# A change to a kernel

A Trainium2 kernel in Tile. Each change is traced through the code before it is run; then its result is given, and at the end why.

## The inputs

From the reference program:

~~~python
D_MODEL = 1024
BATCH = 1
SEQ = 256
DEPTH = 2
GRID_W = 64
CTX_LEN = 256
D_MIX = D_MODEL
N_HEADS_MLA = 8
QK_NOPE_DIM = 64
QK_ROPE_DIM = 32
QK_HEAD_DIM = QK_NOPE_DIM + QK_ROPE_DIM
V_HEAD_DIM = 64
Q_LORA_RANK = 384
KV_LORA_RANK = 256
D_ATTN = N_HEADS_MLA * V_HEAD_DIM
D_CONV = D_MIX // 4
CONV_WIDTH = 31
D_POOL = D_MIX // 4
POOL_WINDOWS = (2, 4, 8, 16)
POOL_GROUP_DIM = D_POOL // len(POOL_WINDOWS)
ROPE_THETA = 10000.0
Q_BLOCK = 128
OFF_Q = 0
OFF_KV = OFF_Q + Q_LORA_RANK
OFF_KR = OFF_KV + KV_LORA_RANK
OFF_CONV = OFF_KR + QK_ROPE_DIM
OFF_POOL = OFF_CONV + 2 * D_CONV
D_IN = OFF_POOL + D_POOL
N_GROUPS = 4
EXPERTS_PER_GROUP = 8
N_EXPERTS = N_GROUPS * EXPERTS_PER_GROUP
TOP_K_IN_GROUP = 2
D_EXPERT = D_MODEL // 4
LN_EPS = 1e-5
RMS_EPS = 1e-6
DEEPNORM_ALPHA = (2 * DEPTH) ** 0.25
DEEPNORM_BETA = (8 * DEPTH) ** -0.25
kernel_name = "hymba_mla_conformer_pool_hmoe_diffusion_trunk"
~~~

The reference program's inputs, by name, type and shape:

~~~text
x: float32 [1, 256, 1024]
c: float32 [1, 1024]
ctx: float32 [1, 256, 1024]
c_ctx: float32 [1024]
w_ada: float32 [2, 1024, 6144]
b_ada: float32 [2, 6144]
w_in: float32 [2, 1024, 1440]
g_q: float32 [2, 384]
w_uq: float32 [2, 384, 768]
g_kv: float32 [2, 256]
w_ukv: float32 [2, 256, 1024]
conv_w: float32 [2, 31, 256]
conv_b: float32 [2, 256]
conv_ln_g: float32 [2, 256]
conv_ln_b: float32 [2, 256]
pool_w: float32 [2, 4, 64, 64]
pool_scale: float32 [2, 256]
w_out: float32 [2, 1024, 1024]
ln1_g: float32 [2, 1024]
ln1_b: float32 [2, 1024]
w_router_group: float32 [2, 1024, 4]
b_router_group: float32 [2, 4]
w_router_expert: float32 [2, 1024, 32]
b_router_expert: float32 [2, 32]
w_gate: float32 [2, 32, 1024, 256]
w_up: float32 [2, 32, 1024, 256]
w_down: float32 [2, 32, 256, 1024]
ln2_g: float32 [2, 1024]
ln2_b: float32 [2, 1024]
~~~

## The kernel

This version passes the check below. Parts that the changes do not touch are left out, as marked.

~~~python
import math
from contextlib import ExitStack
import concourse.bass as bass
import concourse.tile as tile
from concourse import mybir
from concourse.bass import ds
from concourse._compat import with_exitstack
FT = mybir.dt.float32
FR = mybir.dt.float32r
BF = mybir.dt.bfloat16
I32 = mybir.dt.int32
AF = mybir.ActivationFunctionType
OP = mybir.AluOpType
AX = mybir.AxisListType
D = 1024
L = 2
# ... lines 17 to 21 left out
ALPHA = (2 * L) ** 0.25
# ... lines 23 to 31 left out
def trunk(ctx: ExitStack, tc: tile.TileContext, a, out, dbg=None, cap=CAP):
    nc = tc.nc
    V, S, G, T = nc.vector, nc.scalar, nc.gpsimd, nc.tensor
    MP = bass.MemoryType.PSUM
    def dump(name, ap):
        if dbg is not None and name in dbg:
            nc.gpsimd.dma_start(dbg[name], ap)
    per = ctx.enter_context(tc.tile_pool(name="per", bufs=1))
# ... lines 40 to 47 left out
        for n, c0 in (("a", 672), ("g", 928), ("p", 1184)):
# ... lines 49 to 65 left out
        for hf in range(2):
            for bb in (1, 0):
                plan.append((("out", l, hf, bb), w[:, 4 * bb:4 * bb + 4, 512 * hf:512 * hf + 512], (4, 512)))
    def expert(nm, l, pick):
        if nm == "wd":
            return [pick(a["w_down"][l]).rearrange("o (p j) c -> p (o j) c", j=2)]
        h = int(nm[1])
        return [pick(a[w][l]).rearrange("o (p j) c -> p (o j) c", j=8)[:, 4 * h:4 * h + 4, :]
                for w in ("w_gate", "w_up")]
# ... lines 75 to 102 left out
        for key in ((0, 3), (0, 4), (0, 5)) if l == 0 else ((1, 4),):
# ... lines 104 to 111 left out
    issued, done_n, live = [0], [0], {}
# ... lines 113 to 116 left out
    def pump():
        while issued[0] < len(plan) and free:
            key, src, shp = plan[issued[0]]
# ... lines 120 to 125 left out
            if callable(src):
                src = src()
# ... lines 128 to 134 left out
    def get(key):
        return live[key][0]
# ... lines 137 to 140 left out
        if not any(t is r for r in retired):
# ... lines 142 to 156 left out
        slot(per.tile([128, 2048], FT, name=f"ring{k}"))
# ... lines 158 to 170 left out
    G.iota(iot, pattern=[[1, 512]], base=1, channel_multiplier=0, allow_small_or_imprecise_dtypes=True)
    tokid = per.tile([128, 4], FT, name="tokid")
    G.iota(tokid, pattern=[[128, 4]], base=1, channel_multiplier=1, allow_small_or_imprecise_dtypes=True)
# ... lines 174 to 183 left out
    V.scalar_tensor_tensor(sg, sg, 1.0, cv, op0=OP.add, op1=OP.mult)
# ... lines 185 to 187 left out
    G.iota(d4, pattern=[[-1, 4]], base=4, channel_multiplier=0, allow_small_or_imprecise_dtypes=True)
    d8 = per.tile([128, 8], FT, name="d8")
    G.iota(d8, pattern=[[-1, 8]], base=8, channel_multiplier=0, allow_small_or_imprecise_dtypes=True)
    caps = per.tile([128, 7], FT, name="caps")
    G.iota(caps, pattern=[[cap, 7]], base=cap, channel_multiplier=0, allow_small_or_imprecise_dtypes=True)
# ... lines 193 to 196 left out
    def big(tag, shape, dt, name):
        return per.tile(shape, dt, tag=tag, name=name)
# ... lines 199 to 207 left out
    SC1, SC2, G1, G2 = 0, 2, 4, 6
    LN1G, LN1B, LN2PG, LN2PB, LN2G, LN2B = 8, 9, 10, 11, 12, 13
# ... lines 210 to 229 left out
        ps = psum()
        ada_mm(l, sec, ps, 0, 4)
        ada_add(l, sec, ps)
    def ada_scales(l, rows, e):
        A = misc[:, 1024:1280]
# ... lines 235 to 238 left out
    def ada_rows(l, rows):
        A = misc[:, 1024:1280]
# ... lines 241 to 243 left out
        V.tensor_tensor(B, B, raw[l, 1], op=OP.add)
# ... lines 245 to 249 left out
        for src in (A, B):
# ... lines 251 to 254 left out
    def row_to_all(dst, src, r, q0, nq):
        v = src.rearrange("(q r) c -> r q c", r=32)[r:r + 1, q0:q0 + nq]
        nc.sync.dma_start(dst.rearrange("p (q c) -> p q c", q=nq), v.to_broadcast([128, nq, 256]))
# ... lines 258 to 262 left out
    def mixing(l, P, norm):
        nq = 4 if l == 0 else 2
        NQ = 128 * nq
        ns = nq // 2
        with ExitStack() as cs:
            sb = cs.enter_context(tc.tile_pool(name=f"A{l}", bufs=1, reuse_waits="tile"))
            pp = cs.enter_context(tc.tile_pool(name=f"PA{l}", bufs=8, space=MP, reuse_waits="tile"))
            def psum():
                return pp.tile([128, 512], FT, tag="p", name="p")
            def t2(dt, n=512):
                return sb.tile([128, n], dt, tag="t2", name="t2", bufs=11)
            def wtile(dt):
                return sb.tile([128, 1024], dt, tag="w", name="w", bufs=4)
# ... lines 276 to 306 left out
            A_, B_ = ada_rows(l, rows)
            cA, cB = ada_channels(A_, B_)
            def tokens_T(s_):
                cols = slice(256 * s_, 256 * s_ + 256)
# ... lines 311 to 373 left out
            def windows(b):
# ... lines 375 to 377 left out
                for lev in range(2 if b == 0 else 4):
                    h = 1 if lev == 0 else 2 ** (lev - 1)
                    s_t = pw_[:, lev % 2, :]
                    if lev == 0:
                        G.tensor_copy(s_t[:, 0:1], s_prev[:, 0:1])
                        G.tensor_tensor(s_t[:, 1:W], s_prev[:, 0:W - 1], s_prev[:, 1:W], op=OP.add)
                        lo_e, hi_e = 1, W
                    else:
                        G.tensor_tensor(s_t[:, lo_e + h:hi_e - h], s_prev[:, lo_e:hi_e - 2 * h],
# ... lines 387 to 389 left out
                    sums.append(s_t)
                mx = mx_[b]
                mxs.append(mx)
                for hh in range(2):
                    src = sums[2 * b + hh]
                    pr = slice(64 * hh, 64 * hh + 64)
                    V.tensor_tensor(mx[pr, :NQ].rearrange("p (s c) -> p s c", c=256),
                                    src[pr, 8:8 + 528].rearrange("p (s c) -> p s c", c=264)[:, :ns, :256],
                                    icnt[pr, b, :][:, None, :].to_broadcast([64, ns, 256]), op=OP.mult)
                V.tensor_tensor(mx[:, :NQ].rearrange("p (s c) -> p s c", c=256),
                                mx[:, :NQ].rearrange("p (s c) -> p s c", c=256),
                                pu[:, 8:8 + 528].rearrange("p (s c) -> p s c", c=264)[:, :ns, :256],
                                op=OP.subtract)
            for b in range(2):
                pq = proj_block(get(("p", l)), b)
                S.activation(pus[b][:, 8:8 + 528].rearrange("p (s c) -> p s c", c=264)[:, :ns, :256],
# ... lines 406 to 409 left out
            def lowrank(nm, toks, width, pss, n0=0, n1=4):
                for n in range(n0, n1):
                    hh, jq = divmod(n, 2)
                    w = get((nm, l, hh))
                    wh, wl = wsplit(w[:, 2 * jq:2 * jq + 2, :], 2 * width)
                    if jq:
                        done((nm, l, hh))
                    for jj in range(2):
                        j = 4 * hh + 2 * jq + jj
                        for k, t in enumerate(toks):
# ... lines 420 to 423 left out
            def rms_T(pss, width, nj, g, dst=None):
                nb = len(pss)
                ss = sb.tile([128, 4], FT, tag="ss", name="ss", bufs=2)
# ... lines 427 to 432 left out
                for k in range(nb):
                    n = t2(FT)
                    V.tensor_scalar(n[:, :width], pss[k][:, :width], ss[:, k:k + 1], None, op0=OP.mult)
                    qn.append(n)
                parts = []
                for jj in range(nj):
# ... lines 439 to 441 left out
                    hi, lo = dst[jj] if dst else (t2(FR), t2(FR))
# ... lines 443 to 446 left out
                    parts.append((hi, lo))
                return parts
            pk_ = lowrank("k", range(4), 288, [psum() for _ in range(4)])
            pq_ = [psum() for _ in range(nq)]
            lowrank("q", range(nq), 384, pq_, 0, 1)
            kr = sb.tile([128, 4, 32], FT, tag="kr", name="kr")
# ... lines 453 to 456 left out
            lowrank("q", range(nq), 384, pq_, 1, 4)
# ... lines 458 to 462 left out
            for y in range(2):
                G.tensor_tensor(tv[:, :, :, y, :], kv_[:, :, :, 1 - y, :], sv[:, :, :, y, :], op=OP.mult)
            G.tensor_tensor(tr[:, 1], kr[:, 0:2, :], cos, op=OP.mult)
            G.tensor_tensor(kr[:, 0:2, :], tr[:, 0], tr[:, 1], op=OP.add)
            G.tensor_copy(kr4, kr[:, :, None, :].to_broadcast([128, 4, 4, 32]))
            mixh, mixl = (blocks(b, 8, 512, FR, "mix") for b in ("b0", "b1"))
            qT = rms_T(pq_, 384, 3, P["gq"], list(zip(mixh, mixl))[:3])
# ... lines 470 to 479 left out
            kt2 = sb.tile([128, 4, 512], FT, tag="kt2", name="kt2")
# ... lines 481 to 483 left out
            w = get(("ukv", l)).rearrange("p j (h c) -> p j h c", h=8)
# ... lines 485 to 490 left out
            for h in range(H):
                rows_ = slice(64, 128) if h % 2 == 0 else slice(0, 64)
# ... lines 493 to 496 left out
            def k_pair(hp):
                ps = psum()
                cols = slice(128 * hp, 128 * hp + 128)
                for j in range(2):
                    for n, (x1, x2) in enumerate(((wkh, kT[j][0]), (wkh, kT[j][1]), (wkl, kT[j][0]))):
                        T.matmul(ps, x1[:, j, cols], x2, start=(j == 0 and n == 0), stop=(j == 1 and n == 2))
                S.activation(KT[2 * hp][0:64, :], ps[0:64, :], AF.Copy)
                V.tensor_copy(KT[2 * hp + 1][64:128, :], ps[64:128, :])
            def q_pair(hp):
                w = get(("uq", l, hp // 2))
                wh, wl = wsplit(w[:, :, 256 * (hp % 2):256 * (hp % 2) + 256], 768)
                for e in range(2):
                    ps = psum()
                    cols = slice(128 * e, 128 * e + 128)
                    for j in range(3):
                        T.matmul(ps[:, :NQ], wh[:, j, cols], qT[j][0][:, :NQ], start=(j == 0), stop=False)
                        T.matmul(ps[:, :NQ], wh[:, j, cols], qT[j][1][:, :NQ], start=False, stop=False)
                        T.matmul(ps[:, :NQ], wl[:, j, cols], qT[j][0][:, :NQ], start=False, stop=(j == 2))
                    V.tensor_tensor(QT[2 * hp + e][:, 0:256], ps[:, 0:256], ropeT[:, e, :], op=OP.mult)
                    if nq == 4:
# ... lines 517 to 529 left out
            cst = sb.tile([128, 4, 6], FT, tag="cst", name="cst")
            cmv = sb.tile([128, 4, 2], FT, tag="cmv", name="cmv")
            crs = sb.tile([128, 4], FT, tag="crs", name="crs")
            cps = []
            for t in range(nq):
# ... lines 535 to 537 left out
                V.bn_stats(cst[:, t, :], ps[:, :256])
                V.bn_aggr(cmv[:, t, :], cst[:, t, :])
                cps.append(ps)
            V.tensor_scalar(crs[:, :nq], cmv[:, :nq, 1], LN_EPS, None, op0=OP.add)
            rsqrt(crs[:, :nq], crs[:, :nq], nq)
            cns = []
            for t in range(nq):
# ... lines 545 to 547 left out
                cns.append(n)
            for b in range(2):
                ps = psum()
                for t in range(nq):
# ... lines 552 to 562 left out
            PS, PN, PT = {}, {}, {}
            sm = sb.tile([128, 8, 3, 4], FT, tag="sm", name="sm")
            def scores(h):
# ... lines 566 to 568 left out
                for t in range(2):
                    ps = psum()
                    T.matmul(ps, QT[h][:, t * 128:(t + 1) * 128], KT[h], start=True, stop=True)
                    PS[h].append(ps)
                if nq == 4:
# ... lines 574 to 577 left out
                    PS[h].append(ps)
                for t in range(2):
                    V.tensor_reduce(sm[:, h, 0, t:t + 1], PS[h][t], op=OP.max, axis=AX.X)
                if nq == 4:
                    V.tensor_reduce(sm[:, h, 0, 2:4], PS[h][2].rearrange("p (t c) -> p t c", t=2),
                                    op=OP.max, axis=AX.X)
                V.tensor_scalar(sm[:, h, 0, :nq], sm[:, h, 0, :nq], -QSCALE, None, op0=OP.mult)
            def softmax(h):
                if h >= H:
                    return
                PN[h] = [t2(FT) for _ in PS[h]]
                for t in range(nq):
                    s_, w_ = (PS[h][t], PN[h][t]) if t < 2 else (
                        PS[h][2][:, (t - 2) * 256:(t - 1) * 256], PN[h][2][:, (t - 2) * 256:(t - 1) * 256])
                    S.activation(w_, s_, AF.Exp, bias=sm[:, h, 0, t:t + 1], scale=QSCALE,
                                 accum_out=sm[:, h, 1, t:t + 1])
                V.reciprocal(sm[:, h, 2, :nq], sm[:, h, 1, :nq])
                for t in range(nq):
                    w_ = PN[h][t] if t < 2 else PN[h][2][:, (t - 2) * 256:(t - 1) * 256]
                    V.tensor_scalar(w_, w_, sm[:, h, 2, t:t + 1], None, op0=OP.mult)
            def p_T(h):
                PT[h] = []
                for c in range(2):
# ... lines 601 to 610 left out
                    PT[h].append(o)
                if nq == 4:
# ... lines 613 to 619 left out
                    PT[h].append(o)
            def pv(h):
# ... lines 622 to 628 left out
                if nq == 4:
# ... lines 630 to 639 left out
            def out_part(hf, bi):
                if bi == 0:
                    ops[hf] = [psum() for _ in range(nq)]
                bb = 1 - bi
                w = get(("out", l, hf, bb))
                parts = [wsplit(w[:, 2 * b2:2 * b2 + 2, :], 1024, V) for b2 in range(2)]
                order = [(b2, t) for b2 in range(2) for t in range(nq)]
                if hf == 1 and bi == 1:
                    order = [(b2, t) for t in range(nq) for b2 in range(2)]
                for b2, t in order:
# ... lines 650 to 656 left out
            def bc_row(src, r, dst=None):
                tl = dst or [t2(FT) for _ in range(2)]
                for hf in range(2):
                    row_to_all(tl[hf], src, r, 2 * hf, 2)
                return tl
            def to_dram(r, nm):
                d = dr.tile([128, 256], FT, tag=nm, name=nm)
# ... lines 664 to 666 left out
            twice = sb.tile([128, 36], FT, tag="twice", name="twice")
            G.tensor_tensor(twice, ident[:, 0:36], ident[:, 64:100], op=OP.add)
            def router(A_, B_):
                cA, cB = ada_channels(A_, B_)
                wb = sb.tile([128, ns, 513], FT, tag="wb", name="wb")
                G.memset(wb, 0.0)
                ps = psum()
                for j in range(8):
                    T.matmul(ps[:36, :ns], P["wr"][:, j, :], cB[:, j, SC2:SC2 + ns], start=(j == 0), stop=(j == 7))
                for s in range(ns):
                    w_ = wb[:, s, 0:512].rearrange("p (j c) -> p j c", j=8)
                    V.tensor_tensor(w_[:, :, :36], P["wr"], cA[:, :, SC2 + s:SC2 + s + 1].to_broadcast([128, 8, 36]), op=OP.mult)
                    wrs.append(w_)
                    V.tensor_tensor(wb[:36, s, 512:513], ps[:36, s:s + 1], P["brb"][:36], op=OP.add)
                    brs.append(wb[:, s, 512:513])
# ... lines 682 to 686 left out
            for h in range(H):
# ... lines 688 to 699 left out
                    pv(h - 1)
                if h == 5:
                    A_, B_ = ada_rows(l, rows)
                    dA = to_dram(A_, "dA")
            cA, cB = router(A_, B_)
            if l:
                for c in ("c0", "c1"):
                    slot(big(c + "b", [128, 2048], FT, "slot"))
                lg_ = [bc_row(a["rpack"][l, :, 2, :], r) for r in (LN2PG, LN2PB)]
                for t in range(nq):
                    for hf in range(2):
                        xs = x[:, t, hf * 512:(hf + 1) * 512]
# ... lines 712 to 717 stand in the diff
                ga = [bc_row(dA, SC2 + s, [kt2[:, 2 * s + k, :] for k in range(2)]) for s in range(ns)]
                be = [bc_row(dB, SC2 + s) for s in range(ns)]
            st = sb.tile([128, 4, 2, 6], FT, tag="st", name="st")
            for hf in range(2):
                cols = slice(hf * 512, (hf + 1) * 512)
                out_part(hf, 1)
                for t in range(nq):
                    o = ops[hf][t] if hf else t2(FT)
                    V.tensor_tensor(o, ops[hf][t], gate[t // 2][hf], op=OP.mult)
                    if l == 0:
                        V.scalar_tensor_tensor(x[:, t, cols], x[:, t, cols], ALPHA, o, op0=OP.mult, op1=OP.add)
                    else:
                        (V if hf else G).tensor_tensor(x[:, t, cols], x[:, t, cols], o, op=OP.add)
                    V.bn_stats(st[:, t, hf, :], x[:, t, cols])
                    if hf:
                        mv = sb.tile([128, 4], FT, tag="mv", name="mv", bufs=4)
                        stats_chain(st[:, t], mv[:, 0:2], mv[:, 2:3], mv[:, 3:4])
# ... lines 735 to 737 left out
            h2h, h2l = (blocks(b, nq, D, FR, "h2") for b in ("c0", "c1"))
            lg = per.tile([128, 4, 36], FT, tag="lg", name="lg")
            h2_, hT_ = (blocks(b, nq, D, FT, "hn") for b in ("b0", "b1"))
            def exact(t):
                h2 = x[:, t, :]
                if ns == 2:
                    h2 = h2_[t]
                    for hf in range(2):
                        cols = slice(hf * 512, (hf + 1) * 512)
                        V.tensor_tensor(h2[:, cols], x[:, t, cols], ga[t // 2][hf], op=OP.mult)
                        (G if t in PA else V).tensor_tensor(h2[:, cols], h2[:, cols], be[t // 2][hf], op=OP.add)
                S.activation(h2h[t], h2, AF.Copy)
                (G if t % 2 else V).tensor_tensor(h2l[t], h2, h2h[t].bitcast(FT), op=OP.subtract)
            todo = [(1, s_, j) for s_ in ((1, 0) if l == 0 else (5,)) for j in range(4)]
            held = {}
            def fill_ada(n):
                for _ in range(min(n, len(todo))):
                    l_, s_, j = todo.pop(0)
                    if j == 0:
                        held[s_] = psum()
                    ada_mm(l_, s_, held[s_], j, j + 1)
# ... lines 759 to 769 left out
            def logits(t):
# ... lines 771 to 775 left out
                lt = sb.tile([128, 128], FT, tag="lt", name="lt", bufs=2)
                if l:
                    V.tensor_scalar(lt, ps[:, :128], brs[t // 2], None, op0=OP.add)
                else:
                    S.activation(lt, ps[:, :128], AF.Identity, bias=brs[t // 2])
                ps = psum()
                T.matmul(ps[:, :36], lt, twice, start=True, stop=True)
                V.tensor_copy(lg[:, t, :], ps[:, :36])
            rows_T(0)
            for t in range(nq):
                fill_ada(FILL[l][1 + t])
                if t + 1 < nq:
                    rows_T(t + 1)
                logits(t)
# ... lines 790 to 795 stand in the diff
                n = math.prod(shape)
                v = scr[:, so[0]:so[0] + n]
                so[0] += n
                if len(shape) == 2:
                    v = v.rearrange("p (a b) -> p a b", a=shape[0])
                elif len(shape) == 3:
                    v = v.rearrange("p (a b c) -> p a b c", a=shape[0], b=shape[1])
                return v
            def keep_(shape, nm, dt=FT):
                return per.tile([128] + shape, dt, tag=f"r_{nm}", name=nm)
            gl = lg[:, :nb, 0:4]
            el = lg[:, :nb, 4:36].rearrange("p b (g e) -> p b g e", g=4)
            r1 = rt([nb, 1], "r1")
            gs = rt([nb, 4], "gs")
            eq4 = rt([nb, 4], "eq4")
            g1h = rt([nb, 4], "g1h")
            psel = rt([nb, 1], "psel")
# ... lines 813 to 818 left out
            e84 = rt([nb, 8, 4], "e84")
            e8 = rt([nb, 8], "e8")
# ... lines 821 to 827 left out
            for k in range(2):
                mk = rt([nb, 1], f"m{k}")
                ok = rt([nb, 8], f"o{k}")
                rk = rt([nb, 1], f"rk{k}")
# ... lines 832 to 838 left out
                o.append(ok)
                m.append(mk)
            m8 = rt([nb, 8], "m8")
# ... lines 842 to 847 left out
            for t in range(nb):
                T.matmul(ps[:, t * 32:(t + 1) * 32], upper, Mv[:, t, :], start=True, stop=(t == 0),
                         skip_group_check=True)
                for t_ in range(t):
                    T.matmul(ps[:, t * 32:(t + 1) * 32], ones, Mv[:, t_, :], start=False, stop=(t_ == t - 1),
# ... lines 853 to 861 left out
            dm = rt([nb, 1], "dm")
            w1 = rt([nb, 1], "w1")
            w2 = rt([nb, 1], "w2")
            V.tensor_tensor(dm, m[1], m[0], op=OP.subtract)
            S.activation(dm, dm, AF.Exp)
            V.tensor_scalar(w1, dm, 1.0, None, op0=OP.add)
            V.reciprocal(w1, w1)
            V.tensor_tensor(w1, w1, psel, op=OP.mult)
            V.tensor_tensor(w2, dm, w1, op=OP.mult)
            c8 = rt([nb, 8], "c8")
            c8b = rt([nb, 8], "c8b")
            G.tensor_tensor(c8, o[0], w1.to_broadcast([128, nb, 8]), op=OP.mult)
            G.tensor_tensor(c8b, o[1], w2.to_broadcast([128, nb, 8]), op=OP.mult)
            G.tensor_tensor(c8, c8, c8b, op=OP.add)
            G.tensor_scalar(c8, c8, 0.5, None, op0=OP.mult)
            C = keep_([nb, 4, 8], "C")
            G.tensor_tensor(C, g1b, c8[:, :, None, :].to_broadcast([128, nb, 4, 8]), op=OP.mult)
            info = keep_([nb, 16, 6], "info", FR)
            Cp = C.rearrange("p b g (i s) -> p b (g i) s", s=2)
            G.tensor_copy(info[:, :, :, 0], tokid[:, :nb, None].to_broadcast([128, nb, 16]))
            G.tensor_copy(info[:, :, :, 5], tokid[:, :nb, None].to_broadcast([128, nb, 16]))
            G.tensor_copy(info[:, :, :, 1:3], Cp)
            G.tensor_tensor(info[:, :, :, 3:5], Cp, info[:, :, :, 1:3].bitcast(FT), op=OP.subtract)
# ... lines 885 to 887 left out
            for s_ in held:
                ada_add(1, s_, held[s_])
            if l:
                dA = to_dram(ada_scales(l, rows, V), "dA")
                slot(cr[:, 0:2048])
                slot(misc[:, 0:2048])
            dump(f"lg{l}", lg[:, :nq, :])
        return h2h, h2l, (cA, cB), pos, cnt, C, info, dA
    def moe(l, h2h, h2l, mod, pos, cnt, C, info, dA):
        last = l == L - 1
        nb = 4 if l == 0 else 2
        ns = nb // 2
        with ExitStack() as cs:
            sb = cs.enter_context(tc.tile_pool(name=f"M{l}", bufs=1, reuse_waits="tile"))
            pp = cs.enter_context(tc.tile_pool(name=f"PM{l}", bufs=1, space=MP, reuse_waits="tile"))
            def pbank(tag):
                return pp.tile([128, 512], FT, tag=tag, name=tag, bufs=2)
            def gu_bank():
# ... lines 906 to 932 stand in the diff
                if key != "v":
                    XT[key] = XTS[key % 2]
                ps = pbank("x")
                for jj in range(2):
                    j = 2 * part + jj
                    for t in range(nb):
                        for k, h2 in enumerate((h2h, h2l)):
                            T.matmul(ps[:, jj * 256:jj * 256 + n], h2[t][:, j::8], g[:, t, :n],
                                     start=(t == 0 and k == 0), stop=(t == nb - 1 and k == 1), skip_group_check=True)
                o_, i_ = XT[key][part // 2][:, 2 * (part % 2):2 * (part % 2) + 2, :n], ps.rearrange("p (j c) -> p j c", j=2)[:, :, :n]
                if ns == 1:
# ... lines 944 to 954 left out
            def half(gu, xt, o0, ws, h, halves):
                for j in range(4 * h, 4 * h + 4):
                    for s in halves:
                        T.matmul(gu[64 * s:64 * s + 64, :].rearrange("p (g c) -> p g c", g=2),
                                 xt[h][:, j % 4, o0 + 64 * s:o0 + 64 * s + 64],
                                 ws[s].rearrange("p g (j c) -> p g j c", j=4)[:, :, j % 4, :],
                                 start=(j == 0), stop=(j == 7), skip_group_check=True, tile_position=(0, 64 * s))
            def hidden(gu, R, tag="hd"):
                th = sb.tile([128, 256], FT, tag="th", name="th", bufs=1)
                hd = sb.tile([128, 256], FT, tag=tag, name="hd", bufs=1)
                S.activation(th[:R], gu[:R, 0:256], AF.Tanh, scale=0.5)
                V.scalar_tensor_tensor(hd[:R], th[:R], 1.0, gu[:R, 0:256], op0=OP.add, op1=OP.mult)
                V.tensor_tensor(hd[:R], hd[:R], gu[:R, 256:512], op=OP.mult)
                return hd
            def hid_T(hd, R):
                ps = pbank("y")
                for k in range(2):
                    T.transpose(ps[:, k * 128:k * 128 + R], hd[:R, k::2], ident[:R, :R])
                ht = sb.tile([128, 2, 128], FT, tag="go" if R == 64 else "ht", name="ht", bufs=1)
                S.activation(ht[:, :, :R], ps[:, :256].rearrange("p (k c) -> p k c", k=2)[:, :, :R], AF.Copy)
                return ht
            def down(key, ht, ws, halves, oh, ol, R):
                w = IW[key][:R, 6:7]
                for hf in range(2):
                    cols = slice(hf * 512, (hf + 1) * 512)
                    ps = pbank("d")
                    for k in range(2):
                        for s in halves:
                            T.matmul(ps[64 * s:64 * s + 64, :], ht[:, k, 64 * s:64 * s + 64],
                                     ws[s][:, k, cols], start=(k == 0), stop=(k == 1),
                                     skip_group_check=True, tile_position=(0, 64 * s))
# ... lines 986 to 992 stand in the diff
                    ps = pbank("y")
                    for i, key in enumerate(items):
                        for k in range(2):
# ... lines 996 to 1022 stand in the diff
                for k, t_ in enumerate(tl):
# ... lines 1024 to 1030 stand in the diff
                return onehot(pos[:, :, 4 * q:4 * q + 4], 4)
            g_ = hot(0)
            ov = sb.tile([128, 32, (128 * nb) // cap - 1], FT, tag="xv", name="ov")
            novf, novi = rt([1], "novf"), rt([1], "novi", I32)
            V.tensor_tensor(ov, cnt[:, :, None].to_broadcast(ov.shape), caps[:, None, :ov.shape[2]].to_broadcast(ov.shape),
                            op=OP.is_gt)
            V.tensor_reduce(novf, ov.rearrange("p a b -> p (a b)"), op=OP.add, axis=AX.X)
            V.tensor_copy(novi, novf)
            nov = nc.values_load(novi[0:1, 0:1], min_val=0, max_val=(256 * nb) // cap)
            rem, posr = rt([32], "rem"), rt([nb, 32], "posr")
            def left():
                V.tensor_scalar(rem, cnt, -float(cap), None, op0=OP.add)
                V.tensor_scalar(posr, pos, -float(cap), None, op0=OP.add)
            def number(ei):
                return nc.values_load(ei[0:1, 0:1], min_val=0, max_val=E - 1)
            def pick():
                e1, mx1, ei, d32 = rt([32], "e1"), rt([1], "mx1"), rt([1], "ei", I32), rt([32], "d32")
                V.tensor_scalar(d32, iot[:, 0:32], -1.0, 33.0, op0=OP.mult, op1=OP.add)
                V.tensor_reduce(mx1, rem, op=OP.max, axis=AX.X)
                V.tensor_scalar(e1, rem, mx1, None, op0=OP.is_equal)
                V.tensor_tensor(e1, e1, d32, op=OP.mult)
                V.tensor_reduce(mx1, e1, op=OP.max, axis=AX.X)
                V.tensor_scalar(e1, e1, mx1, None, op0=OP.is_equal)
# ... lines 1054 to 1067 stand in the diff
                V.memset(pv2, 0.0)
                V.tensor_tensor(t32, posr, eb, op=OP.mult)
                V.tensor_reduce(pv2[:, :, 0], t32, op=OP.add, axis=AX.X)
                V.tensor_tensor(t32, C.rearrange("p b g e -> p b (g e)"), eb, op=OP.mult)
                V.tensor_reduce(wv[:, :, 0], t32, op=OP.add, axis=AX.X)
                for k in (0, 5):
                    V.tensor_copy(inf[:, :, k], tokid[:, :nb])
                for k in (1, 2):
                    V.tensor_copy(inf[:, :, k:k + 1], wv)
                for k in (3, 4):
# ... lines 1078 to 1090 stand in the diff
                O["o"] = (oh, ol)
# ... lines 1092 to 1125 stand in the diff
                half(gu, XT[i // 2], 128 * (i % 2), [get(e) for e in es], h, (0, 1))
                for e in es:
                    done(e)
                return gu
            def pair_slots(q):
                for k in range(2):
                    slots(2 * q + k, g_, 128 * k, info[:, :, 2 * q + k, :])
            units = []
# ... lines 1134 to 1140 stand in the diff
            def run(i, place):
                for f in steps.get((i, place), ()):
# ... lines 1143 to 1151 stand in the diff
                    kept["ht"] = hid_T(kept["hd"], 64)
                def v_out():
                    pass_out(kept["ht"], get(("wd", "v")), O_h[:, (VP[2] + 1) % 3, :], O_l[:, (VP[2] + 1) % 3, :])
                    done(("wd", "v"))
                step(VP[0], "end", v_in)
                step(VP[1], "end", v_hidden)
                step(VP[2], "hidden", v_T)
                step(VP[2], "end", v_out)
# ... lines 1160 to 1168 stand in the diff
                gather(0, g_, 256, part)
                if part == 1:
# ... lines 1171 to 1176 stand in the diff
                if i == NP - 2 and not last:
                    retired.append(more_)
                es = (2 * i, 2 * i + 1)
                gu = gu_next
                hd = hidden(part_half(gu, i, 1), 128)
                def feed(k):
                    if more:
                        gather(q + 1, g_, 256, 2 * odd + k)
                if odd or not more:
                    scatters(nb // 2)
                else:
                    feed(0)
                run(i, "hidden")
                ht = hid_T(hd, 128)
# ... lines 1191 to 1193 left out
                if i + 1 < NP:
                    gu_next = part_half(gu_bank(), i + 1, 0)
                if odd:
                    scatters(nb // 2)
                    feed(1)
                oh, ol = O_h[:, i % 3, :], O_l[:, i % 3, :]
                down(i, ht, [get(("wd", l, e)) for e in es], (0, 1), oh, ol, 128)
                for e in es:
                    done(("wd", l, e))
                O[i] = (oh, ol)
                if not odd:
                    scatters(nb // 2)
                    feed(1)
                    scatters(nb // 2)
                elif more:
# ... lines 1209 to 1238 stand in the diff
                    for hf in range(2):
                        cols = slice(hf * 512, (hf + 1) * 512)
                        o_t = sb.tile([128, 512], FT, tag="g" if t * hf else "tm", name="o_t", bufs=1 if t * hf else 3)
                        if (t, hf) == SHARE:
                            S.activation(o_t, x[:, t, cols], AF.Identity, bias=mv[:, t, 3:4], scale=mv[:, t, 2:3])
                            G.tensor_tensor(o_t, o_t, fw[:, 0, cols], op=OP.mult)
                            G.tensor_tensor(o_t, o_t, fw[:, 1, cols], op=OP.add)
                        else:
                            V.scalar_tensor_tensor(o_t, x[:, t, cols], mv[:, t, 0:1], fw[:, 0, cols],
                                                   op0=OP.subtract, op1=OP.mult)
                            V.scalar_tensor_tensor(o_t, o_t, mv[:, t, 2:3], fw[:, 1, cols], op0=OP.mult, op1=OP.add)
                        nc.sync.dma_start(out[0, t * 128:(t + 1) * 128, cols], o_t)
        return lambda t: S.activation(x[:, t, :], x[:, t, :], AF.Identity, bias=mv[:, t, 3:4], scale=mv[:, t, 2:3])
    norm = None
    for l in range(L):
        if dbg is not None and "stop" in dbg and dbg["stop"] <= 2 * l:
# ... lines 1255 to 1257 left out
        if dbg is not None and "stop" in dbg and dbg["stop"] <= 2 * l + 1:
# ... lines 1259 to 1264 left out
def _pack(v):
# ... lines 1266 to 1271 left out
    ev = np.concatenate([w[..., :64], w[..., 64:], sw], -1)
    od = np.concatenate([w[..., 64:], sw, w[..., :64]], -1)
    o["uq"] = np.ascontiguousarray(np.where((np.arange(8) % 2 == 0)[:, None], ev, od).reshape(L, 384, 1024))
# ... lines 1275 to 1277 left out
    for l in range(L):
# ... lines 1279 to 1291 left out
        ba = v["b_ada"][l].reshape(6, D)
        one = np.ones(D, f)
        for s in range(2):
            for k, sec in enumerate((1, 4, 2, 5)):
                put(0, 2 * k + s, ba[sec])
            for k, sec in enumerate((0, 3)):
# ... lines 1298 to 1312 left out
    o["ppack"], o["rpack"] = pp, rp
    return o
def _shape_constants():
# ... lines 1316 to 1326 left out
    for k, w in enumerate((2, 4, 8, 16)):
# ... lines 1328 to 1343 left out
def kernel(**inputs):
# ... lines 1345 to 1351 left out
    for k, v in vals.items():
        arrays[f"in_{k}_dram"] = v
        args[k] = nc.dram_tensor(f"in_{k}_dram", v.shape, _mybir.dt.from_np(v.dtype), kind="ExternalInput").ap()
    out = nc.dram_tensor("out_0_dram", (1, 256, D), FT, kind="ExternalOutput").ap()
# ... lines 1356 to 1359 left out
~~~

## The check

Each version is built for the chip and then run in the instruction-level simulator with its race detector on. The run must end, and the outputs must be finite and agree with the reference within bounds. A version can fail by a data race, a semaphore race, a deadlock, NaN or inf, wrong values, a read of memory that it has not written, or a refusal by the build. The simulator fills memory that was never written with NaN and refuses most reads of bytes that still belong to an earlier tile. Tile gives a tile its slot at its first write; tiles of one tag take their slots in the order in which the code first writes them, while other ready work may be reordered; a deadlock over slots is found when the kernel is built. The race detector takes semaphore waits and drains, with what follows from them, as order. Queue order serves between TensorE's matmuls and transposes, except in the row-tile case below; on another engine it does not order a compute instruction's write after an earlier compute instruction's read, whatever the distance. It also counts as data races, when nothing orders them, two engines on one PSUM bank and 32-partition quadrant, reads included; two matmuls from different row tiles of one tiling mode into one bank and quadrant; and two Pool instructions in which different Q7 cores both read or both write the same 16 partitions, the cores being counted from each operand's start partition. A wait on an engine's compute instruction covers its earlier compute instructions. Most reads of SBUF or PSUM bytes last written under another tensor's name are refused, padding included.

## Change 1, to the kernel above

~~~diff
--- before.py
+++ after.py
@@ -712,6 +712,8 @@
                         V.scalar_tensor_tensor(xs, xs, ALPHA, lg_[0][hf], op0=OP.mult, op1=OP.mult)
                         V.scalar_tensor_tensor(xs, lg_[1][hf], ALPHA, xs, op0=OP.mult, op1=OP.add)
             gate = [bc_row(dA, G1 + s) for s in range(ns)]
+            if l:
+                lg1_ = [bc_row(a["rpack"][l, :, 2, :], r) for r in (LN1G, LN1B)]
             if ns == 2:
                 dB = to_dram(B_, "dB")
                 kt2 = sb.tile([128, 4, 512], FT, tag="kt2", name="kt2")
@@ -790,6 +792,12 @@
             fill_ada(FILL[l][-1])
             for t in range(nq):
                 exact(t)
+            if l:
+                for t in range(nq):
+                    for hf in range(2):
+                        xs = x[:, t, hf * 512:(hf + 1) * 512]
+                        V.scalar_tensor_tensor(xs, xs, ALPHA, lg1_[0][hf], op0=OP.mult, op1=OP.mult)
+                        V.scalar_tensor_tensor(xs, lg1_[1][hf], ALPHA, xs, op0=OP.mult, op1=OP.add)
             nb = nq
             scr, so = t2(FT), [0]
             def rt(shape, nm):
@@ -906,27 +914,26 @@
                 return pp.tile([128, 512], FT, tag="gu", name="gu", bufs=2)
             def rt(shape, nm, dt=FT):
                 return sb.tile([128] + shape, dt, tag=f"r_{nm}", name=nm)
-            O_h, O_l = (big(b + "a", [128, 3, D], FR, "O") for b in ("b0", "b1"))
             xt_ = sb.tile([128, 8, 256], FT, tag="xt", name="xt")
-            XTS = ([xt_[:, 0:4, :], xt_[:, 4:8, :]],
-                   [big(b + "b", [128, 4, 256], FT, "xt") for b in ("b0", "b1")])
+            XTS = [[xt_[:, 0:4, :], xt_[:, 4:8, :]]]
             GT, IW, XT, O = {}, {}, {}, {}
             def onehot(posv, n, tag="g"):
                 g = sb.tile([128, nb, n, 64], FR, tag=tag, name=tag, bufs=1)
                 V.tensor_tensor(g, iot[:, None, None, :64].to_broadcast([128, nb, n, 64]),
                                 posv[:, :, :, None].to_broadcast([128, nb, n, 64]), op=OP.is_equal)
                 return g.rearrange("p b s k -> p b (s k)")
-            def slots(key, g, c0, infov):
+            def slots(key, g, c0, infov, gt=None):
                 pi = pbank("y")
                 for t in range(nb):
                     T.matmul(pi[:, :6], g[:, t, c0:c0 + 128], infov[:, t, :], start=(t == 0), stop=(t == nb - 1))
-                own = last and key == "o"
+                own = key == "o"
                 iw = sb.tile([128, 8], FT, tag="iwo" if own else "iw", name="iw", bufs=1 if own else 4)
                 S.activation(iw[:, :6], pi[:, :6], AF.Copy)
                 V.tensor_tensor(iw[0:64, 6:7], iw[0:64, 1:2], iw[0:64, 3:4], op=OP.add)
                 V.tensor_tensor(iw[64:128, 6:7], iw[64:128, 2:3], iw[64:128, 4:5], op=OP.add)
                 IW[key] = iw
-                gt = sb.tile([128, nb * 128], FR, tag="gto" if own else "gt", name="gt", bufs=1 if own else 4)
+                if gt is None:
+                    gt = sb.tile([128, nb * 128], FR, tag="gto" if own else "gt", name="gt", bufs=1 if own else 4)
                 V.tensor_scalar(gt, iot[:, :nb * 128], iw[:, 0:1], None, op0=OP.is_equal)
                 GT[key] = gt
             def gather(key, g, n, part):
@@ -986,7 +993,7 @@
                     S.activation(oh[:R, cols], ps[:R], AF.Copy, scale=w)
                     V.scalar_tensor_tensor(ol[:R, cols], ps[:R], w, oh[:R, cols].bitcast(FT),
                                            op0=OP.mult, op1=OP.subtract)
-            def scatter(t, items, R, eng=(G, G), halves=(0, 1)):
+            def scatter(t, items, R, gates, eng=(G, G), halves=(0, 1)):
                 n = len(items)
                 for hf in halves:
                     cols = slice(hf * 512, (hf + 1) * 512)
@@ -996,27 +1003,14 @@
                             T.matmul(ps, GT[key][:R, t * 128:(t + 1) * 128], O[key][k][:R, cols],
                                      start=(i == 0 and k == 0), stop=(i == n - 1 and k == 1))
                     tm = sb.tile([128, 512], FT, tag="tm", name="tm", bufs=3)
-                    V.tensor_tensor(tm, ps, g2[t // 2][hf], op=OP.mult)
+                    V.tensor_tensor(tm, ps, gates[t // 2][hf], op=OP.mult)
                     eng[hf].tensor_tensor(x[:, t, cols], x[:, t, cols], tm, op=OP.add)
             NP = E // 2
-            def ln_rows(c0, n):
-                r_ = [sb.tile([128, 256 * n], FT, tag="lnb", name="lnb", bufs=2) for _ in range(2)]
-                for t_, r in zip(r_, (LN1G, LN1B)):
-                    row_to_all(t_, a["rpack"][l, :, 2, :], r, c0, n)
-                return r_
-            def residual(r_, c0, n):
-                cols = slice(256 * c0, 256 * (c0 + n))
-                if ns == 2:
-                    for t_ in r_:
-                        G.tensor_scalar(t_, t_, ALPHA, None, op0=OP.mult)
+            def residual():
                 for t in range(nb):
-                    e, xs = G if t % 2 else V, x[:, t, cols]
-                    if ns == 2:
-                        e.tensor_tensor(xs, xs, r_[0], op=OP.mult)
-                        e.tensor_tensor(xs, xs, r_[1], op=OP.add)
-                    else:
-                        V.scalar_tensor_tensor(xs, xs, ALPHA, r_[0], op0=OP.mult, op1=OP.mult)
-                        V.scalar_tensor_tensor(xs, r_[1], ALPHA, xs, op0=OP.mult, op1=OP.add)
+                    e, xs = G if t % 2 else V, x[:, t, :]
+                    e.tensor_tensor(xs, xs, r_[0], op=OP.mult)
+                    e.tensor_tensor(xs, xs, r_[1], op=OP.add)
             def gate2():
                 n = 2 * ns
                 tl = [sb.tile([128, 256 * n], FT, tag="lnb", name="lnb", bufs=2) for _ in range(2)]
@@ -1024,7 +1018,13 @@
                     row_to_all(t_, dA, G2 + k * (ns - 1), 2 * k * (2 - ns), n)
                 v = [t_[:, 512 * hf:512 * hf + 512] for t_ in tl for hf in range(ns)]
                 return [v[2 * s_:2 * s_ + 2] for s_ in range(ns)]
-            r_ = ln_rows(0, 2 * ns)
+            if last:
+                g2 = gate2()
+            else:
+                r_ = [sb.tile([128, D], FT, tag="lnb", name="lnb", bufs=2) for _ in range(2)]
+                for t_, r in zip(r_, (LN1G, LN1B)):
+                    row_to_all(t_, a["rpack"][l, :, 2, :], r, 0, 4)
+                    G.tensor_scalar(t_, t_, ALPHA, None, op0=OP.mult)
             more_ = sb.tile([128, 2048], FT, tag="slot", name="slot")
             slot(more_)
             def hot(q):
@@ -1054,14 +1054,7 @@
                 V.tensor_scalar(mx1, mx1, -1.0, 32.0, op0=OP.mult, op1=OP.add)
                 V.tensor_copy(ei, mx1)
                 return e1, ei
-            def weights(ei, ws):
-                ev = number(ei)
-                for nm, v in zip(("g0", "g1", "wd"), ws):
-                    src = expert(nm, l, lambda w: w[ds(ev, 1)])
-                    n = 2 // len(src)
-                    for k, w in enumerate(src):
-                        nc.gpsimd.dma_start(v[:, k * n:k * n + n].rearrange("p a (j c) -> p (a j) c", c=w.shape[2]), w)
-            def pass_in(e1):
+            def take(e1):
                 eb = e1[:, None, :].to_broadcast([128, nb, 32])
                 t32, pv2, wv = rt([nb, 32], "t32"), rt([nb, 2], "pv2"), rt([nb, 1], "wv")
                 inf = rt([nb, 6], "inf", FR)
@@ -1078,13 +1071,15 @@
                     V.tensor_tensor(inf[:, :, k:k + 1], wv, inf[:, :, 1:2].bitcast(FT), op=OP.subtract)
                 V.scalar_tensor_tensor(rem, e1, -float(cap), rem, op0=OP.mult, op1=OP.add)
                 V.scalar_tensor_tensor(posr, eb, -float(cap), posr, op0=OP.mult, op1=OP.add)
+                return pv2, inf
+            def pass_in(pv2, inf, gt=None):
                 go = onehot(pv2, 2, "go")
-                slots("o", go, 0, inf)
+                slots("o", go, 0, inf, gt)
                 return go
-            def pass_hidden(w0, w1, xs):
+            def pass_hidden(w0, w1):
                 gu = gu_bank()
                 for h, w in enumerate((w0, w1)):
-                    half(gu, XT[xs], 0, [w], h, (0,))
+                    half(gu, XT["v"], 0, [w], h, (0,))
                 return hidden(gu, 64, "xv")
             def pass_out(ht, wd, oh, ol):
                 down("o", ht, [wd], (0,), oh, ol, 64)
@@ -1092,34 +1087,48 @@
             def xv_rows():
                 xv = sb.tile([128, 8, 64], FT, tag="xv", name="xv")
                 XT["v"] = [xv[:, 0:4, :], xv[:, 4:8, :]]
-            st = sb.tile([128, 4, 2, 6], FT, tag="st", name="st")
-            def sum_up():
-                for t in range(nb):
-                    for hf in range(2):
-                        V.bn_stats(st[:, t, hf, :], x[:, t, hf * 512:(hf + 1) * 512])
             def further(n0):
                 with tc.If(nov > n0):
-                    if n0 == 0:
+                    wv = big("b0a", [128, 3, 1024], FT, "wv")
+                    ov_ = big("b1a", [128, 3, 1024], FR, "ov")
+                    if n0:
+                        gates = g2
+                    else:
                         left()
+                        residual()
+                        V.memset(r_[0], 1.0)
+                        V.memset(r_[1], 0.0)
+                        gates = [wv[:, 2, :], big("b0b", [128, 1024], FT, "gv")]
+                        for s_, g in enumerate(gates):
+                            row_to_all(g, dA, G2 + s_, 0, 4)
+                        gates = [[g[:, 512 * hf:512 * hf + 512] for hf in range(2)] for g in gates]
                     with tc.For_i(0, nov - n0, 1):
                         e1, ei = pick()
-                        ws = [big(b + "a", [128, 2, 1024], FT, "wv") for b in ("b0", "b1")]
-                        ws.append(sb.tile([128, 2, D], FT, tag="xt", name="wd"))
-                        weights(ei, ws)
-                        oh, ol = (big(b + "b", [128, D], FR, "ov") for b in ("b0", "b1"))
+                        ev = number(ei)
+                        go = pass_in(*take(e1), ov_[:, 2, :nb * 128])
                         xv_rows()
-                        go = pass_in(e1)
                         for part in range(4):
                             gather("v", go, 64, part)
-                        pass_out(hid_T(pass_hidden(ws[0], ws[1], "v"), 64), ws[2], oh, ol)
+                        w = wv[:, 0:2, :]
+                        def weights(nm):
+                            src = expert(nm, l, lambda w_: w_[ds(ev, 1)])
+                            n = 2 // len(src)
+                            for k, w_ in enumerate(src):
+                                nc.gpsimd.dma_start(
+                                    w[:, k * n:k * n + n].rearrange("p a (j c) -> p (a j) c", c=w_.shape[2]), w_)
+                            return w
+                        gu = gu_bank()
+                        for h in range(2):
+                            half(gu, XT["v"], 0, [weights(f"g{h}")], h, (0,))
+                        ht = hid_T(hidden(gu, 64, "xv"), 64)
+                        pass_out(ht, weights("wd"), ov_[:, 0, :], ov_[:, 1, :])
                         for t in range(nb):
-                            scatter(t, ("o",), 64)
-                    sum_up()
+                            scatter(t, ("o",), 64, gates)
             if last:
                 left()
                 e1_, ei_ = pick()
                 extra.append(number(ei_))
-                xv_rows()
+                taken = take(e1_)
                 slot(sb.tile([128, 2048], FT, tag="fw", name="fw"))
             def part_half(gu, i, h):
                 es = [(f"g{h}", l, e) for e in (2 * i, 2 * i + 1)]
@@ -1134,7 +1143,7 @@
             def scatters(n):
                 for _ in range(min(n, len(units))):
                     t, hf, keys = units.pop(0)
-                    scatter(t, keys, 128, halves=(hf,))
+                    scatter(t, keys, 128, g2, halves=(hf,))
             kept, steps = {}, {}
             def step(i, place, f):
                 steps.setdefault((i, place), []).append(f)
@@ -1143,9 +1152,9 @@
                     f()
             def one_pass():
                 def v_in():
-                    kept["go"] = pass_in(e1_)
+                    kept["go"] = pass_in(*taken)
                 def v_hidden():
-                    kept["hd"] = pass_hidden(get(("g0", "v")), get(("g1", "v")), "v")
+                    kept["hd"] = pass_hidden(get(("g0", "v")), get(("g1", "v")))
                     done(("g0", "v"))
                     done(("g1", "v"))
                 def v_T():
@@ -1160,9 +1169,7 @@
                 for k in range(4):
                     step(VP[0] + 1 + k // 2, ("hidden", "turned")[k % 2], lambda k=k: gather("v", kept["go"], 64, k))
                     step(VP[2] + 1, ("hidden", "turned")[k % 2],
-                         lambda k=k: scatter(k // 2, ("o",), 64, halves=(k % 2,)))
-            if last:
-                one_pass()
+                         lambda k=k: scatter(k // 2, ("o",), 64, g2, halves=(k % 2,)))
             order = ExitStack()
             order.enter_context(tc.manual_schedule(engines={mybir.EngineType.PE}))
             for part in range(4):
@@ -1171,6 +1178,14 @@
                     gu_next = part_half(gu_bank(), 0, 0)
             pair_slots(0)
             g_ = hot(1)
+            order.close()
+            further(1 if last else 0)
+            if last:
+                xv_rows()
+                one_pass()
+            O_h, O_l = (big(b + "a", [128, 3, D], FR, "O") for b in ("b0", "b1"))
+            XTS.append([big(b + "b", [128, 4, 256], FT, "xt") for b in ("b0", "b1")])
+            order.enter_context(tc.manual_schedule(engines={mybir.EngineType.PE}))
             for i in range(NP):
                 q, odd = divmod(i, 2)
                 more = q + 1 < NP // 2
@@ -1209,30 +1224,25 @@
                     pair_slots(q + 1)
                     if q + 2 < NP // 2:
                         g_ = hot(q + 2)
-                if i < ns - 1 + 2 * (2 - ns):
-                    c0, n = 2 * i, 2 * ns
-                    residual(r_, c0, n)
-                    if ns == 1 and i == 0:
-                        r_ = ln_rows(2, 2)
-                    else:
-                        g2 = gate2()
+                if i == 0 and not last:
+                    residual()
+                    g2 = gate2()
                 if odd and more:
                     units += [(t, hf, (i - 1, i)) for t in range(nb) for hf in range(2)]
                 run(i, "end")
             order.close()
-            for hf in range(2):
-                for t in range(nb):
-                    scatter(t, (NP - 2, NP - 1), 128, eng=(V, G), halves=(hf,))
-            sum_up()
             if last:
                 fw = sb.tile([128, 2, D], FT, tag="fw", name="fw")
                 for k, r in enumerate((LN2G, LN2B)):
                     row_to_all(fw[:, k, :], a["rpack"][l, :, 2, :], r, 0, 4)
             else:
                 ada(1, 2, lambda: pbank("x"))
-            further(1 if last else 0)
+            st = per.tile([128, 4, 2, 6], FT, tag="stx", name="stx")
             mv = per.tile([128, 4, 4], FT, tag="mvx", name="mvx")
             for t in range(nb):
+                for hf in range(2):
+                    scatter(t, (NP - 2, NP - 1), 128, g2, eng=(V, G), halves=(hf,))
+                    V.bn_stats(st[:, t, hf, :], x[:, t, hf * 512:(hf + 1) * 512])
                 stats_chain(st[:, t], mv[:, t, 0:2], mv[:, t, 2:3], mv[:, t, 3:4])
             if last:
                 for t in range(nb):
~~~

### Trace

1. Hunks in order.
 - Mixing, l=1: four `t2` tiles `lg1_` are loaded from `rpack` rows LN1G and LN1B.
 - Mixing, l=1, after `exact`: x is scaled in place with `lg1_`.
 - moe head: `O_h`, `O_l` and the second `XTS` pair move later; `slots` gains `gt`; `own` becomes `key == "o"`.
 - `scatter` gains `gates`; `ln_rows` goes; `residual` handles layer 0 only.
 - `g2 = gate2()` early for the last layer; for layer 0, `r_` becomes two [128,1024] `lnb` tiles scaled by ALPHA.
 - `weights` moves into `further`; `pass_in` is split into `take` (tags `r_t32`, `r_pv2`, `r_wv`, `r_inf`) and `pass_in`.
 - `further` uses `b0a`, `b1a` and, in layer 0, `b0b`; it is called before the expert loop. In the last layer `taken = take(e1_)` precedes it.
 - `st` moves to `per` tag `stx`; the final scatters and statistics are merged.

2. Does the in-place scaling of x at l=1 reach `exact` too early? `exact(t)` reads `x[:, t, :]` in `S.activation(h2h[t], h2, AF.Copy)` and in the subtraction for `h2l`. The new writes are traced after all `exact(t)` calls, and Tile records the write after read. The arithmetic is that of the removed `ns == 1` branch: x·ALPHA·r0, then r1·ALPHA + x. Values agree.

3. Do four more `t2` tiles exhaust 11 slots? At l=1 the long-lived ones are `gate` (2) and `lg1_` (4), with `o = t2(FT)` passing through for hf=0. Layer 0 already holds `gate` (4) and `be` (4) at the same place, which is more. The hidden lines inside the span cannot be counted, but nothing printed exceeds 11.

4. `gates` and shapes in `further`. `wv` is [128,3,1024] FT, 12288 bytes, equal to `O_h`'s [128,3,D] on `b0a`; `ov_` matches on `b1a`; `gv` is 4096 bytes, as `[128, 4, 256]` on `b0b`. `row_to_all(g, dA, G2 + s_, 0, 4)` fills 4·256 columns. `weights("g0")` has two sources, n=1, destination [128,4,256] each; `weights("wd")` has one, n=2, destination [128,2,1024]. `ov_[:, 2, :nb * 128]` has 512 columns at nb=4 and 256 at nb=2. The three weight loads share `w`, and each is ordered against the previous matmuls by Tile's dependencies. Shapes are legal.

5. Layer 0 when the If is taken or skipped. If taken, `residual()` applies the affine, then `V.memset(r_[0], 1.0)` and `V.memset(r_[1], 0.0)` make the later `residual()` an identity. If skipped, the later call does the work. Both leave x right before the main scatters.

6. PSUM across the If. `gu_next = part_half(gu_bank(), 0, 0)` leaves one `gu` bank open; `further` takes the second of `bufs=2`. Each PSUM tile has its own bank, so no `first_mm` in `further` clears the open one; the Trainium skill's PSUM page states that only the bank containing the output is cleared. `XTS` has one entry when `gather(0, ...)` runs, index 0, and the second is appended before key 1.

7. Tag `xv` (one buffer) in `further`: `xv` is read by `half`, then `hd` is first written by `scalar_tensor_tensor`, after the matmuls whose result it needs. For the last layer `xv_rows()` now stands after `further(1)`, so its tile is not held across the If.

8. Other tiles the last layer carries across the If: `taken = take(e1_)` returns `pv2, inf`. They are made by `pv2, wv = rt([nb, 2], "pv2"), ...` and `inf = rt([nb, 6], "inf", FR)`, where moe's `rt` is `sb.tile([128] + shape, dt, tag=f"r_{nm}", name=nm)` and `sb` has `bufs=1`. So `r_pv2` and `r_inf` have one slot each.
 Who reads them? `kept["go"] = pass_in(*taken)` in `v_in`, registered by `step(VP[0], "end", v_in)` and emitted by `run(i, "end")` within the expert loop. That is after `further(1)` in the code.

9. What stands between? `further(1)` traces, inside the If and the For_i, `go = pass_in(*take(e1), ov_[:, 2, :nb * 128])`. This calls `take` again: `V.memset(pv2, 0.0)` is the first write of a second `r_pv2` tile. It needs the only slot, which the first tile gives up when all its accessors are done, `v_in`'s `onehot(pv2, 2, "go")` among them.
 Tracing is static, so it makes no difference whether nov exceeds 1 at run time.

10. Can `v_in`'s read be scheduled ahead of the If, freeing the slot? That `onehot` writes a tile of tag `go`, `bufs=1`. Tiles of one tag are first written in code order, and an earlier `go` tile in the code is the onehot's in `further`, which reads the second `pv2`. The chain is: second `pv2` write → needs the first `pv2` released → needs `v_in`'s onehot → its `go` tile comes after `further`'s `go` → needs the second `pv2`. It closes on itself.
 `r_inf` has the same form: the first `inf` is read by `slots("o", go, 0, inf, gt)` in `v_in`, after that `go`; the second is written in `further`.

11. Did the earlier code have this? There `pass_in(e1_)` made `pv2` and consumed it at once at `VP[0]`, and `further` ran after the expert loop, so each `r_pv2` tile was done before the next. The split into `take` and the move of `further` together create the overlap. The value of `VP` is not printed, but `v_in` is emitted only by `run` within the loop, after `further`, whatever its index.

12. Layer 0: does the same arise there? `take` is called only inside `further(0)`, once, and consumed there. `r_` is held across the If, but nothing inside asks for another `lnb` tile. No cycle in layer 0.

13. `order` is closed and entered again, which an ExitStack permits. `st` on `per` is fully written for t < nb before `stats_chain`; the merged final scatters use `g2`, already defined. These hold.

14. Weighing: the values, shapes and banks that could be followed agree. The single-slot tiles `r_pv2` and `r_inf`, kept live over a region that asks for the same tags, form a cycle on every schedule, in the last layer's trace. Slot deadlocks are found at build, so the forecast is a deadlock before any simulated run.

Verdict before the run: it deadlocks (chance of passing: 5 in 100).

### Result

The version deadlocked.

~~~text
DeadlockException: Deadlock detected!
Tile pv2_6638 (needed by I-6586, BassTileConditionalBlock from kernel.py::1091) is waiting for a slot of tag 'r_pv2' of pool 'M1' (bufs=1); all of that tag's slots are held by pv2_6489.
Tile g_6938 (needed by I-6939, InstTensorTensor from kernel.py::922) is waiting for a slot of tag 'g' (without tag= or offset=, a tile's tag is its name) of pool 'M1' (bufs=1); all of that tag's slots are held by g_6583.
Tile fw_8339 (needed by I-8340, InstDMACopy from kernel.py::257) is waiting for a slot of tag 'fw' (without tag= or offset=, a tile's tag is its name) of pool 'M1' (bufs=1); all of that tag's slots are held by fw_6505.
If the tiles on a line above must be live at the same time, raise bufs= for their tag or give some of them another tag.
  line 1366, in kernel: with tile.TileContext(nc) as tc:
~~~

## Trying a fix

Steps 8 to 10 found this fault: pv2_6489 is the tile kept in `taken`, pv2_6638 the one asked for inside `further(1)`, tag `r_pv2`, bufs=1. The waits for g_6583 and fw_6505 likely follow from it. A repair needs separate slots for the kept pv2 and inf.

~~~diff
--- before.py
+++ after.py
@@ -1055,8 +1055,8 @@
                 V.tensor_copy(ei, mx1)
                 return e1, ei
-            def take(e1):
+            def take(e1, own=""):
                 eb = e1[:, None, :].to_broadcast([128, nb, 32])
-                t32, pv2, wv = rt([nb, 32], "t32"), rt([nb, 2], "pv2"), rt([nb, 1], "wv")
-                inf = rt([nb, 6], "inf", FR)
+                t32, pv2, wv = rt([nb, 32], "t32"), rt([nb, 2], "pv2" + own), rt([nb, 1], "wv")
+                inf = rt([nb, 6], "inf" + own, FR)
                 V.memset(pv2, 0.0)
                 V.tensor_tensor(t32, posr, eb, op=OP.mult)
@@ -1129,5 +1129,5 @@
                 e1_, ei_ = pick()
                 extra.append(number(ei_))
-                taken = take(e1_)
+                taken = take(e1_, "k")
                 slot(sb.tile([128, 2048], FT, tag="fw", name="fw"))
             def part_half(gu, i, h):
~~~

The kept tiles take tags `r_pv2k` and `r_infk`, so `take` inside the If finds its own slots free and the cycle opens. The other tiles of `take` are consumed within it. The cost is 16 and 48 bytes per partition before padding, in `M1` only, which likely has room beside the larger `M0`. The risk is a fault that the deadlock hid: a race or a wrong value in the moved conditional region. A pass is more likely than not. Chance of passing: 76 in 100.

The patched version passed the check.

The run confirms that separate tags for the kept pair remove the deadlock, and that the waits on `g` and `fw` went with it. The patched version was not run on a chip. The patch cures the fault for the check and adds no order. It gives up only 64 bytes per partition in `M1` before padding, and no part of the change. The other tiles that `take` makes need no tag of their own: `t32` and `wv` are consumed inside `take`.

## Why change 1 failed

A tag with one buffer serves one live tile at a time, and tiles of one tag are first written in code order. The first half of the rule comes from `bufs=1` on moe's pool, the second from the check's text. Before the change, `pass_in` made `pv2` and `inf` and read them within one call, so neither was live when the conditional region asked for the same tag.

On a chip. The build stops while the instructions are being ordered, so no program exists and nothing reaches a chip.

The trace in hindsight. Steps 8 to 10 decided it: the carried tiles, the second request inside the If, and the `go` order that prevents an early read. Recounted: `wv` is 3·1024·4 = 12288 bytes, and `gv` is 4096. Of the carried pair's tags the message names only `r_pv2`; the same cycle on `r_inf` follows from the code, and the patched version renames that tag too, so no run tested it alone. Step 3 left hidden lines inside its `t2` span uncounted, and step 11 lacked `VP`, but neither carried the finding. The patched version keeps the in-place scaling with its four `t2` tiles, the early `further`, the identity `r_` and the open `gu` bank, and it built and passed. The printed result does not show whether either `further` region was entered at run time, so the pass does not by itself settle the values that the identity `r_` gives.

To carry over. When a change splits making a tile from using it and moves a block in between, list the tags of every tile carried across and see whether the block's requests for that tag, together with the tiles carried across, exceed its `bufs`, even under an If that may never run.
